# A change to a kernel

A Trainium2 kernel in raw Bass. Each change is traced through the code before it is run; then its result is given, and at the end why.

## The inputs

From the reference program:

~~~python
D_MODEL = 1024
BATCH = 1
SEQ = 256
DEPTH = 2
CHUNK = 64
Q_BLOCK = 128
NORM_EPS = 1e-6
RWKV_HEADS = 8
RWKV_HEAD_DIM = 64
RWKV_WIDTH = RWKV_HEADS * RWKV_HEAD_DIM
DECAY_LORA = 64
ICLR_LORA = 64
GATE_LORA = 128
DECAY_SCALE = math.exp(-0.5)
LNX_EPS = 64e-5
MLA_HEADS = 8
Q_LORA = 384
KV_LORA = 256
QK_NOPE = 64
QK_ROPE = 32
V_HEAD = 64
ROPE_THETA = 10000.0
D_FF = 2816
N_EXPERTS = 8
TOP_K = 2
D_FF_EXPERT = 3584
N_DENSE = (DEPTH + 1) // 2
N_MOE = DEPTH // 2
SHIFT_SIZES = (RWKV_WIDTH, RWKV_WIDTH, RWKV_WIDTH, DECAY_LORA, ICLR_LORA, GATE_LORA)
REST_SIZES = (Q_LORA, KV_LORA, QK_ROPE, D_MODEL, D_MODEL)
SHIFT_WIDTH = sum(SHIFT_SIZES)
IN_WIDTH = SHIFT_WIDTH + sum(REST_SIZES)
HEAD_DIM = 64
A_HEADS = 8
IDX_HEADS = 4
IDX_DIM = 64
TOPK_MAX = 256
B_HEADS = 4
B_VDIM = 2 * HEAD_DIM
D_A = A_HEADS * HEAD_DIM
D_B = B_HEADS * B_VDIM
FFN_HIDDEN = -(-8 * D_MODEL // (3 * 256)) * 256
EPS = 1e-6
DENSE_Q_BLOCK = 128
SPARSE_Q_BLOCK = 32
POS_OFFSET_MAX = 4096
def setup_inputs(seed=0):
    out = dict(first_inputs(seed))
    for name, value in second_inputs(seed + 1).items():
        if name != "x":
            out[name + "_2"] = value
    return out
def setup_inputs(seed=0):
    import zlib
    import numpy as np
    out = dict(_drawn_inputs(seed))
    spreads = {}
    factors = {'a0': 3.275,
     'k_k': 4.222,
     'lnx_g': 3.534,
     'lnx_b': 4.752,
     'q_norm': 7.506,
     'kv_norm': 3.501,
     'router_b': 3.096,
     'a_q_norm_2': 8.0,
     'a_k_norm_2': 8.0,
     'idx_k_norm_2': 3.684,
     'b_q_norm_2': 4.416,
     'b_k_norm_2': 4.991,
     'b_subln_2': 3.488}
    for name, (base, spread) in spreads.items():
        noise = np.random.default_rng([zlib.crc32(name.encode()), seed]).standard_normal(out[name].shape)
        drawn = base * np.exp(spread * noise) if base else spread * noise
        out[name] = __import__('jax').numpy.asarray(drawn.astype(out[name].dtype))
    for name, factor in factors.items():
        out[name] = (out[name] * factor).astype(out[name].dtype)
    return out
~~~

## The kernel

This version passes the check below. Parts that the changes do not touch are left out, as marked.

~~~python
import math
from contextlib import ExitStack
import numpy as np
import concourse.bass as bass
import concourse.mybir as mybir
F32 = mybir.dt.float32
I32 = mybir.dt.int32
ALU = mybir.AluOpType
ACT = mybir.ActivationFunctionType
AX = mybir.AxisListType
P = 128
T = 256
TT = T // P
D = 1024
KD = D // P
# ... lines 16 to 22 left out
SHIFT_M = 14
SHIFT_W = SHIFT_M * P
FF = 2816
FF_E = 3584
EXPERTS = 8
FW = 256
# ... lines 29 to 37 left out
STRIP = 32
# ... lines 39 to 47 left out
LATE = NS * STRIP - 3 * STRIP
FE = 512
CHUNKS_E = FF_E // FE
WIDE = 5
WAYS = 512
# ... lines 53 to 110 left out
    def put(name, a, rows=slice(0, P)):
        at, w = CONST[name]
# ... lines 113 to 154 left out
        self.n, self.pos, self.done, self.per = n, 0, [0] * n, 0
# ... lines 156 to 163 left out
        self.before, self.per = list(self.done), per
# ... lines 165 to 167 left out
        self.done = [b + trips * (d - b) for b, d in zip(self.before, self.done)]
def build(nc, A, out):
    ctx = ExitStack()
    with ctx:
        def sb(name, shape, dt=F32):
            return ctx.enter_context(nc.sbuf_tensor(name, shape, dt))
        def sem(name):
            return ctx.enter_context(nc.semaphore(name))
# ... lines 176 to 179 left out
        ones = sb("ones", [P, P])
# ... lines 181 to 183 left out
        sh = sb("sh", [P, SHIFT_M, T])
        qa = sb("qa", [P, 6, T])
        sg = sb("sg", [P, 16, T])
# ... lines 187 to 191 left out
        gain = sb("gain", [P, 8])
# ... lines 193 to 200 left out
        bank = [ctx.enter_context(nc.psum_tensor(f"bank{i}", [P, 512], F32)) for i in range(NB)]
# ... lines 202 to 208 left out
        silu_ready = sem("silu_ready")
# ... lines 210 to 221 left out
        h_ready = sem("h_ready")
# ... lines 223 to 229 left out
        merged = sem("merged")
        mod_full, mod_summed, mod_copied = sem("mod_full"), sem("mod_summed"), sem("mod_copied")
        c_in, ident_in, cpad_zeroed = sem("c_in"), sem("ident_in"), sem("cpad_zeroed")
        out_stored = sem("out_stored")
        pos_in = sem("pos_in")
# ... lines 235 to 241 stand in the diff
        index_roped = sem("index_roped")
# ... lines 243 to 252 left out
        x_squared, squares_added = sem("x_squared"), sem("squares_added")
# ... lines 254 to 259 left out
        x_ready = sem("x_ready")
# ... lines 261 to 264 left out
        sent, heard, used_banks = {}, {}, {}
        def one(name):
            sent[name] = sent.get(name, 0) + 1
            return 1
        def counts_of(who):
# ... lines 270 to 272 left out
            def next_of(name, per=1):
                k = heard[who, name] = heard.get((who, name), 0) + per
                return k
            def read_out(key):
                b, k, per = used_banks[key]
                return drained[b], count(k + 1, per)
            def full(key):
                b, k, per = used_banks[key]
                return filled[b], count(k + 1, per)
            def stepped():
# ... lines 283 to 288 stand in the diff
            return drained[used_banks[key][0]]
# ... lines 290 to 296 left out
        def c(name, lo=0, hi=None):
            a, w = CONST[name]
            return con[:, a + lo:a + (w if hi is None else hi)]
        def over(ap, n):
            return ap.unsqueeze(1).to_broadcast([ap.shape[0], n, ap.shape[-1]])
        def each(ap, n):
            return ap.unsqueeze(2).to_broadcast([ap.shape[0], ap.shape[-1], n])
        ident, blk = c("ident"), c("blk")
# ... lines 305 to 308 left out
        def col2(l, name, j=0, n=1):
            i = l * V2_ROWS + V2[name] + j
            return pv[:, 2, i:i + n]
# ... lines 312 to 334 left out
        sq = h
# ... lines 336 to 346 left out
        FT = FF // P
        hidden = tiles(0, FT)
# ... lines 349 to 354 left out
        DOWN_PARTS = [(0, 4), (8, 4), (16, 3)]
        UP_UNITS, DOWN_UNITS = 2 * (FF // FW - 1), D // FW
        UNIT_PIECES = UP_UNITS + DOWN_UNITS * len(DOWN_PARTS)
# ... lines 358 to 399 left out
        qk, qkr = tiles(0, 20), tiles(5, 20)
# ... lines 401 to 407 left out
        pb2 = W4[:, 0:1536].rearrange("p (b n) -> p b n", b=4)
# ... lines 409 to 414 stand in the diff
        ahead, expert_of, taken, nth, keyed = (table(EXPERTS, EXPERTS) for _ in range(5))
# ... lines 416 to 435 left out
        def _(pe):
# ... lines 437 to 439 left out
            def mm(o, lhsT, rhs, start=True, stop=True, last=False, skip=False):
                ins = nc.tensor.matmul(o, lhsT, rhs, start=start, stop=stop, skip_group_check=skip)
                if wide_release and not last:
                    ins.then_inc(wide_used[wide_release.pop(0)], 1)
                elif release and not last:
                    ins.then_inc(ring_used[release.pop(0)], 1)
                return ins
            def take(key):
                b, k, per = used_banks[key] = banks.next()
                if k or per:
                    pe.wait_ge(drained[b], count(k, per))
                return bank[b], filled[b]
# ... lines 452 to 473 left out
            def piece(kc, n=None):
                s, k, per = slots.next()
                n = n or 2048 // kc
                pe.wait_ge(ring_loaded[s], count(k + 1, per) * 16)
                return s, (lambda k0, lo, hi: ring[:, s, k0 * n + lo:k0 * n + hi])
            def contract(o, kt, lhs, rhs):
                for k in range(kt):
                    ins = mm(o, lhs(k), rhs(k), k == 0, k == kt - 1, last=k == kt - 1)
                return ins
# ... lines 483 to 547 left out
            def keep_busy(n):
                key = ("warm", warm[0])
                warm[0] += 1
                t, f = take(key)
                for i in range(n):
                    ins = mm(t[:, 0:P], ident, con[:, 0:P], last=i in (0, n - 1))
                    if i == 0:
                        ins.then_inc(f, 1)
                ins.then_inc(reader_of(key), 1)
            def first_norm_sums(tag):
                place = []
                def pair(p):
                    if p == 0:
                        place.extend(take(tag + (0,)))
                    t, f = place
                    pe.wait_ge(x_squared, next_of("x_squared"))
                    for k in (2 * p, 2 * p + 1):
                        ins = mm(t[:, 0:T], ones[:, :], sq[:, k, :], k == 0, k == KD - 1, last=k == KD - 1)
                    if p == 3:
                        ins.then_inc(f, 1)
                return pair
            def zeroed_columns(key, take=take):
                t, f = take(key)
                mm(t[:, 0:TT], zeros, con[:, 0:TT], True, False, skip=True)
                return t, f
            def column_sums(t, k, src, by, final=False):
# ... lines 574 to 581 stand in the diff
                    ins = mm(t[:, a * P:(a + 1) * P], ncol[:, at + a:at + a + 1].to_broadcast([P, P]), ident, last=True)
                ins.then_inc(f, 1)
            def norm_sums(tag, take=take, single=False):
                def pair(p):
# ... lines 586 to 589 left out
                    if single:
                        pe.wait_ge(squares_added, next_of("squares_added"))
# ... lines 592 to 595 left out
                    else:
# ... lines 597 to 599 left out
                        pe.wait_ge(x_squared, next_of("x_squared", 3))
                        column_sums(t, 4, sq, one_)
                        column_sums(t, 5, sq, one_)
                        pe.wait_ge(x_squared, next_of("x_squared"))
                        column_sums(t, 6, sq, one_)
                        pe.wait_ge(x_squared, next_of("x_squared"))
                    column_sums(t, 7, sq, one_, True).then_inc(f, 1)
# ... lines 607 to 618 stand in the diff
                        column_sums(t1, k, sq, c("eps", 0, 1))
                        ins = column_sums(t1, k, sqg, ones[:, 0:1], k == 7)
                    ins.then_inc(f1, 1)
# ... lines 622 to 630 stand in the diff
            def project_tile(tag, kt, src, at, held):
# ... lines 632 to 636 left out
                contract(t[:, 0:T], kt, lambda k: w(k, m * P, m * P + P), lambda k: src[:, k, :]).then_inc(f, 1)
                if m == 16 // kt - 1:
                    release.append(s)
            def project(tag, kt, src, pair=None, parts=None, mods=0):
                def part(at, k):
                    if parts and at == 0:
                        pe.wait_ge(parts, next_of("merged"))
                    return src[:, k, :]
                n = 2048 // kt
                for q in range(D // n):
                    hand_mods(mods_ahead(q) if mods else 0)
                    s, w = piece(kt)
                    for m in range(n // P):
                        at = q * (n // P) + m
                        t, f = take(tag + (at,))
                        contract(t[:, 0:T], kt, lambda k: w(k, m * P, m * P + P), lambda k: part(at, k)).then_inc(f, 1)
                        if pair and at in (2, 4, 6):
                            pair(at // 2 - 1)
                    release.append(s)
                if pair:
                    pair(3)
            def ffn_up(key, first):
                s1, w1 = piece(8)
                s3, w3 = piece(8)
                for m in range(2):
                    t, f = take(key + (m,))
                    for half, w in ((0, w1), (1, w3)):
                        for k in range(KD):
                            moving = normed_h(k) if first and m == half == 0 else h[:, k, :]
                            ins = mm(t[:, half * T:half * T + T], w(k, m * P, m * P + P), moving,
                                     k == 0, k == KD - 1, last=(half == 1 and k == KD - 1))
                    ins.then_inc(f, 1)
                release.extend([s1, s3])
# ... lines 670 to 720 left out
            def hand_mods(n):
# ... lines 722 to 735 stand in the diff
                for n in range(UP_UNITS):
# ... lines 737 to 762 left out
            def combine(m, o):
                for j in range(NJ):
# ... lines 765 to 771 stand in the diff
                        ins = nc.tensor.transpose(t[:, i * P:(i + 1) * P], h[:, g * 4 + i, a * P:(a + 1) * P], ident)
# ... lines 773 to 857 left out
                for m in range(KD):
# ... lines 859 to 864 left out
                    else:
# ... lines 866 to 874 stand in the diff
            nc.tensor.transpose(t[:, 0:KD], c_rows, ident[0:KD, 0:KD]).then_inc(f, 1)
# ... lines 876 to 888 left out
            first = first_norm_sums(("n1", 0))
# ... lines 890 to 901 left out
            for l in range(2):
# ... lines 903 to 1160 left out
                else:
                    pe.wait_ge(router_in, next_of("router_in", 32))
                    t, f = take(("logit_parts",))
                    for k in range(KD):
# ... lines 1165 to 1172 stand in the diff
                    pe.wait_ge(squared, next_of("squared"))
                    sums(("hn", l, g), blk, n, sq2, take_beside)
# ... lines 1175 to 1181 left out
                def between(u):
                    if u == 5:
                        head_sums(0)
                    elif u == 9:
                        head_sums(1)
                    elif u == 11:
                        index_scores()
                    elif u == 13:
                        head_sums(2)
                    elif u == 18:
                        head_sums(3)
# ... lines 1193 to 1198 stand in the diff
                            held[:] = piece(8, 256)
                        s, w = held
                        t, f = take(("gt", l, m))
                        lo = m % 2 * P
                        contract(t[:, 0:T], KD, lambda k: w(k, lo, lo + P), lambda k: h[:, k, :]).then_inc(f, 1)
# ... lines 1204 to 1212 left out
                for _, n, kind in B2_PIECES:
# ... lines 1214 to 1216 left out
                    if kind == "nat":
                        for a in range(TT):
# ... lines 1219 to 1223 left out
                            between(u)
                            u += 1
                        nat += 1
# ... lines 1227 to 1234 stand in the diff
                        u += 1
                        for a in range(TT):
# ... lines 1237 to 1239 left out
                            if a:
# ... lines 1241 to 1251 stand in the diff
                            u += 1
# ... lines 1253 to 1259 left out
                attention(("A", l),
                          lambda u, a: qkr[side(u), u // 2, a * P:(a + 1) * P],
                          lambda u, n: qkr[side(u), 4 + u // 2, 0:n],
                          lambda hd, kt: avn[:, kt, hd * 64:hd * 64 + 64], side, take_beside, beside_a)
                pe.wait_ge(ysub, next_of("ysub"))
# ... lines 1265 to 1281 stand in the diff
            def fn(o, i, f, **kw):
                return nc.scalar.activation(o, i, f, **kw)
            def square_pair(p):
                fn(sq[:, 2 * p:2 * p + 2, :], x[:, 2 * p:2 * p + 2, :], ACT.Square).then_inc(x_squared, one("x_squared"))
# ... lines 1286 to 1376 left out
            def scale_mods(first, last):
                for n in range(first, last):
                    s, uses = mod_at_slot[n]
                    act.wait_ge(ring_loaded[s], uses * 16)
                    for k in range(KD):
# ... lines 1382 to 1391 stand in the diff
                for n in range(UP_UNITS + DOWN_UNITS):
# ... lines 1393 to 1398 stand in the diff
                        act.wait_ge(x_ready, next_of("x_ready"))
                        square_pair(n - UP_UNITS - 1)
                    act.wait_ge(*full(unit + ("a",)))
                    fn(to[:, 7, :], psum_of(unit + ("a",))[:, 0:P], ACT.Copy).then_inc(first_copied, one("first_copied"))
                    if mods:
                        ahead = n + 1 if n + 1 < UP_UNITS else UP_UNITS + len(DOWN_PARTS) * (n + 2 - UP_UNITS) - 1
                        scale_mods(scaled, mods_until(ahead + 2))
                        scaled = mods_until(ahead + 2)
# ... lines 1407 to 1636 left out
            for l in range(2):
                if l:
                    column_roots(("m1", l, 0), 0)
                def head_squares(i):
                    g, n = HN_GROUPS[i]
                    fn(sq2[:, 0:n, :], qk[:, g:g + n, :], ACT.Square).then_inc(squared, one("squared"))
                def head_roots(i):
                    g, n = HN_GROUPS[i]
                    if i:
                        act.wait_ge(headscaled, len(HN_GROUPS) * l + i)
# ... lines 1647 to 1653 stand in the diff
                    elif u == 8:
                        act.wait_ge(*read_out(("tr", l, 14)))
# ... lines 1656 to 1698 left out
                for _, n, kind in B2_PIECES:
# ... lines 1700 to 1709 left out
                    elif kind == "idx":
                        act.wait_ge(*full(("tr", l, 10)))
                        nc.scalar.activation(qk[:, 10, :], psum_of(("tr", l, 10))[:, 0:T], ACT.Copy
                                             ).then_inc(reader_of(("tr", l, 10)), 1)
                        between(u)
                        u += 1
                        for a in range(TT):
# ... lines 1717 to 1719 left out
                            between(u)
# ... lines 1721 to 1726 stand in the diff
                            between(u)
# ... lines 1728 to 1733 left out
                fn(sq2[:, :, :], oB2[:, :, :], ACT.Square).then_inc(squared, one("squared"))
# ... lines 1735 to 1752 stand in the diff
            gates = Turns(1)
            V = nc.vector
            def tt(o, a, b, op):
                return V.tensor_tensor(o, a, b, op)
            def ts(o, a, s1, s2=None, op0=ALU.mult, op1=ALU.add):
                return V.tensor_scalar(o, a, s1, s2, op0, op1) if s2 is not None else V.tensor_scalar(o, a, s1, None, op0)
# ... lines 1759 to 1769 left out
            def rows_of(key):
                rows = key[:-1] + ("rows",)
                dve.wait_ge(*full(rows))
                return psum_of(rows)[:, 0:T]
            def rows_read(key):
# ... lines 1775 to 1781 stand in the diff
                    inverse_columns(key)
# ... lines 1783 to 1790 stand in the diff
                    return
                dve.wait_ge(x_squared, next_of("x_squared", len(tiles) * (2 if p == 1 else 1)))
                for t in tiles:
                    ins = tt(t[:, 0:2, :], t[:, 0:2, :], t[:, 2 * p:2 * p + 2, :], ADD)
                if until == 1:
                    ins.then_inc(squares_added, one("squares_added"))
# ... lines 1797 to 1804 left out
                    next_of("x_squared", more * len(tiles))
# ... lines 1806 to 1829 left out
                def scaled(u):
                    b, st = u % 2, 12 + 2 * (u % 2)
                    dve.wait_ge(*full(tag + ("s", u)))
                    t = psum_of(tag + ("s", u))
                    stt(sm[:, b, :], t[:, 0:384], scale, mask, MUL, ADD).then_inc(reader_of(tag + ("s", u)), 1)
                    dve.wait_ge(*read_out(tag + ("s", u)))
                    V.tensor_reduce(small[:, st:st + 1], sm[:, b, 0:P], AX.X, ALU.max)
                    V.tensor_reduce(small[:, st + 1:st + 2], sm[:, b, P:3 * P], AX.X, ALU.max).then_inc(dve_step, 1)
                    dve.wait_ge(dve_step, stepped())
                    ts(small[:, st:st + 2], small[:, st:st + 2], -1.0).then_inc(scores_max, one("scores_max"))
# ... lines 1840 to 1903 left out
            def add_late(i):
# ... lines 1905 to 1910 left out
                for k in range(KD // 2):
                    scaled = w[:, (k + KD // 2) * T:(k + KD // 2 + 1) * T]
# ... lines 1913 to 1921 left out
            def add_half(n, width):
# ... lines 1923 to 1929 left out
                if width > 256:
                    ins.then_inc(dve_step, 1)
# ... lines 1932 to 1938 stand in the diff
                    half = KD // 2 if n < UP_UNITS else DOWN_PARTS[part][1]
# ... lines 1940 to 2004 left out
# ... lines 2005 to 2012 stand in the diff
                    more = n + 1 < UNIT_PIECES
                    part = mods_until(n + 2) - 1 if mods and mods_after(n + 2) else None
# ... lines 2015 to 2188 left out
            for l in range(2):
# ... lines 2190 to 2463 left out
                for ms in ((0, 1), (2, 3), (4, 5), (6,), (7,)) if l else ():
# ... lines 2465 to 2474 left out
                        dve.wait_ge(dve_step, stepped())
# ... lines 2476 to 2487 stand in the diff
                    by = rows_of(("m1", 0, 0))
# ... lines 2489 to 2495 stand in the diff
                    ins.then_inc(dve_step, 1)
                    rows_read(("nf", 0))
                    dve.wait_ge(dve_step, stepped())
                    dve.wait_ge(*read_out(("lam",)))
                    for b in range(2):
                        tt(small[:, 8 + b:9 + b], small[:, 5 + 2 * b:6 + 2 * b], small[:, 4 + 2 * b:5 + 2 * b], SUB).then_inc(dve_step, 1)
                        dve.wait_ge(dve_step, stepped())
                        ts(small[:, 8 + b:9 + b], small[:, 8 + b:9 + b], -LAM_INIT[b], op0=ADD).then_inc(dve_step, 1)
# ... lines 2504 to 2585 left out
                for m in range(KD):
# ... lines 2587 to 2590 left out
                    tt(tmp2[:, m % 4, :], t[:, 0:T], sg[:, m, :], MUL).then_inc(reader_of(("ua", l, m)), 1)
                    dve.wait_ge(*read_out(("ua", l, m)))
                    tt(mrg2[:, m, :], mrg2[:, m, :], tmp2[:, m % 4, :], ADD).then_inc(merged, one("merged"))
                for m in range(KD):
# ... lines 2595 to 2615 stand in the diff
            slots, wide_until = Turns(SLOTS), {}
            def load(src, kc, n):
                s, k, per = slots.next()
                if k or per:
                    sp_.wait_ge(ring_used[s], k + reg[0] * per if per else k)
                if s in wide_until:
                    sp_.wait_ge(wide_used[s // 2], wide_until.pop(s))
                sp_.dma_start(ring[:, s, 0:kc * n].rearrange("p (c n) -> p c n", c=kc), src).then_inc(ring_loaded[s], 16)
            def rows(w):
# ... lines 2625 to 2640 left out
            def fast_ffn(w1, w3, w2, mods=False):
                def begin_mods(piece_):
                    if mods and mods_after(piece_):
                        next_modulation(mods_after(piece_))
                for q in range(FF // FW):
                    for half, w in enumerate((w1, w3)):
                        load(rows(w)[:, :, q * FW:(q + 1) * FW], KD, FW)
                        begin_mods(2 * q + half)
                for g in range(DOWN_UNITS):
                    for j, (k0, half) in enumerate(DOWN_PARTS):
                        load(rows(w2)[:, k0:k0 + 2 * half, g * FW:(g + 1) * FW], 2 * half, FW)
                        begin_mods(2 + UP_UNITS + g * len(DOWN_PARTS) + j)
            for l in range(2):
# ... lines 2654 to 2677 left out
                else:
                    sp_.wait_ge(ids_ready, next_of("ids_ready"))
                    for n, (kind, i, k) in enumerate(PIECES):
# ... lines 2681 to 2690 left out
                        for r in range(EXPERTS):
                            if kind == "d":
                                row = i * FE + k // 2 * P
                                for to, col in ((n - 1) % WIDE, 0), (n % WIDE, WAYS):
                                    src = A["moe_w2"][0, bass.ds(expert[r], 1), row:row + P, col:col + WAYS]
                                    sp_.dma_start(wide[to][:, r * WAYS:(r + 1) * WAYS], src.rearrange("o p n -> p (o n)")
                                                  ).then_inc(wide_loaded[to], 16)
                            else:
                                to = n % WIDE
                                src = A["moe_w1" if kind == "g" else "moe_w3"][0, bass.ds(expert[r], 1), k * P:(k + 1) * P, i * FE:(i + 1) * FE]
# ... lines 2701 to 2704 left out
            for l in range(2):
# ... lines 2706 to 2708 left out
                matrix(A["w_up_a_2"][l], 4)
# ... lines 2710 to 2715 stand in the diff
                r = src.shape[0] if len(src.shape) == 2 else 1
# ... lines 2717 to 2777 left out
def kernel(**inputs):
# ... lines 2779 to 2784 left out
    for name in _INS + ["consts"]:
        a = constants() if name == "consts" else _np.ascontiguousarray(inputs[name])
        arrays[f"in_{name}_dram"] = a
        A[name] = nc.dram_tensor(f"in_{name}_dram", a.shape, _mybir.dt.from_np(a.dtype), kind="ExternalInput").ap()
# ... lines 2789 to 2792 left out
~~~

## The check

Each version is built for the chip and then run in the instruction-level simulator with its race detector on. The run must end, and the outputs must be finite and agree with the reference within bounds. A version can fail by a data race, a semaphore race, a deadlock, NaN or inf, wrong values, a read of memory that it has not written, or a refusal by the build. The simulator fills memory that was never written with NaN and refuses most reads of bytes that still belong to an earlier tile.

## Change 1, to the kernel above

~~~diff
--- before.py
+++ after.py
@@ -235,7 +235,8 @@
         powers_ready = sem("powers_ready")
         probs = sem("probs")
         qnormed = sem("qnormed")
-        scaled_h = sem("scaled_h")
+        scaled_h, scaled_x = sem("scaled_h"), sem("scaled_x")
+        last_copied = sem("last_copied")
         rooted = sem("rooted")
         inverted = sem("inverted")
         roped = sem("roped")
@@ -283,6 +284,8 @@
                 steps[0] += 1
                 return steps[0]
             return reg, count, next_of, read_out, full, stepped
+        def out_rows(first, a, n):
+            return h[:, 2 * a:2 * a + 2, :].rearrange("p j t -> p (j t)") if n == 4 else h[:, first + a, :]
         def psum_of(key):
             return area[used_banks[key][0]]
         def reader_of(key):
@@ -409,6 +412,7 @@
         oA2, oB2 = tiles(18, 4), tiles(19, 4)
         mrg2, tmp2 = tiles(12, 8), tiles(14, 4)
         xg, sqg = tiles(18, 8), sg[:, 0:8, :]
+        x_scaled, row_scale = sg[:, 8:16, :], sh[:, 12, :]
         picked, placed, unpicked = words(16), words(16), words(16)
         keys, ranks, ids, key_of, left, most, more, need = (words(8) for _ in range(8))
         upto, before, base, nth_at, nth_rank = (words(8) for _ in range(5))
@@ -574,8 +578,9 @@
                 for a in range(TT):
                     ins = mm(t[:, a:a + 1], src[:, k, a * P:(a + 1) * P], by, False, final, last=final, skip=True)
                 return ins
-            def norm_rows(key, at, take=take):
-                keep_busy(2)
+            def norm_rows(key, at, take=take, busy=2):
+                if busy:
+                    keep_busy(busy)
                 pe.wait_ge(inverted, next_of("inverted"))
                 t, f = take(key + ("rows",))
                 for a in range(TT):
@@ -607,12 +612,19 @@
                     norm_rows(tag, 2, take)
                     keep_busy(4 if tag[0] in ("n1", "n2") else 2)
                 return pair
+            def late_norm(key, take, sums):
+                def first():
+                    t, f = zeroed_columns(key + (0,), take)
+                    pe.wait_ge(squares_added, next_of("squares_added"))
+                    for k, squares in sums:
+                        if squares:
+                            pe.wait_ge(x_squared, next_of("x_squared", squares))
+                        ins = column_sums(t, k, sq, ones[:, 0:1], k == 7)
+                    ins.then_inc(f, 1)
+                return first, lambda: norm_rows(key, 2, take, 0)
             def two_norm_sums():
-                def pair(p):
-                    if p < 3:
-                        return
-                    (t0, f0), (t1, f1) = zeroed_columns(("nf", 0)), zeroed_columns(("m1", 0, 0))
-                    keep_busy(8)
+                def first():
+                    (t0, f0), (t1, f1) = [zeroed_columns(key, take_beside) for key in (("nf", 0), ("m1", 0, 0))]
                     pe.wait_ge(squares_added, next_of("squares_added"))
                     for k, squares in ((0, 6), (6, 2), (7, 2)):
                         pe.wait_ge(x_squared, next_of("x_squared", squares))
@@ -622,9 +634,7 @@
                     for k in (0, 6, 7):
                         ins = column_sums(t0, k, sq, ones[:, 0:1], k == 7)
                     ins.then_inc(f0, 1)
-                    norm_rows(("m1", 0), 2)
-                    norm_rows(("nf",), 6)
-                return pair
+                return first, lambda: norm_rows(("m1", 0), 2, take_beside, 0)
             def normed_h(k):
                 pe.wait_ge(h_ready, next_of("h_ready"))
                 return h[:, k, :]
@@ -722,14 +732,55 @@
                 for _ in range(n):
                     s, k, _ = slots.next()
                     mod_at_slot[len(mod_at_slot)] = s, k + 1
-            def fast_ffn(key, rows, pair, mods=False):
+            def first_hidden(key, norm):
+                s1, w1 = piece(8)
+                s3, w3 = piece(8)
+                for m in range(2):
+                    t, f = take(key + (m,))
+                    for half, w in ((0, w1), (1, w3)):
+                        for k in range(KD):
+                            if m == half == 0:
+                                pe.wait_ge(scaled_x, next_of("scaled_x"))
+                            ins = mm(t[:, half * T:half * T + T], w(k, m * P, m * P + P), x_scaled[:, k, :],
+                                     k == 0, k == KD - 1, last=(half == 1 and k == KD - 1))
+                        if m == 0:
+                            if half == 1:
+                                ins.then_inc(f, 1)
+                            norm[half]()
+                    if m:
+                        ins.then_inc(f, 1)
+                release.extend([s1, s3])
+                pe.wait_ge(h_ready, next_of("h_ready", KD))
+            def outs(first, n):
+                pe.wait_ge(x_ready, next_of("x_ready", 2 if n > 2 else 1 if first == 4 else 2))
+                if n == 4:
+                    for a in range(TT):
+                        t, f = take(("out", first, a))
+                        for i in range(4):
+                            ins = nc.tensor.transpose(t[:, i * P:(i + 1) * P], x[:, first + i, a * P:(a + 1) * P], ident)
+                        ins.then_inc(f, 1)
+                else:
+                    t, f = take(("out", first, 0))
+                    for a in range(TT):
+                        for i in range(2):
+                            ins = nc.tensor.transpose(t[:, a * T + i * P:a * T + (i + 1) * P],
+                                                      x[:, first + i, a * P:(a + 1) * P], ident)
+                    ins.then_inc(f, 1)
+            def fast_ffn(key, rows, pair, mods=False, norm=None, final=False):
                 def pass_mods(piece_):
                     hand_mods(mods_after(piece_) if mods else 0)
                 def behind(n):
                     pass_mods(n + 2)
                     if mods and n == UNIT_PIECES - 2:
                         folded_columns()
-                ffn_up(key + (0,), True)
+                    if final and n == UNIT_PIECES - 1 - len(DOWN_PARTS):
+                        outs(0, 4)
+                    elif final and n == UNIT_PIECES - 2:
+                        outs(4, 2)
+                if norm:
+                    first_hidden(key + (0,), norm)
+                else:
+                    ffn_up(key + (0,), True)
                 pass_mods(1)
                 pe.wait_ge(*read_out(rows))
                 summed = next_of("token_sums_ready", 1 + len(DOWN_PARTS)) - len(DOWN_PARTS)
@@ -765,7 +816,7 @@
                     ins = mm(o, y_of(j)[:, m * P:(m + 1) * P], pick_out[:, j, :], j == 0, j == NJ - 1,
                              last=j == NJ - 1, skip=True)
                 return ins
-            def experts(norm):
+            def experts():
                 def turned_tokens(a, g):
                     t, f = take(("hnat", a, g))
                     for i in range(4):
@@ -866,9 +917,6 @@
                         ins = combine(m, accum[:, m, :])
                         if m % 2 or m == KD - 2:
                             ins.then_inc(acc_full, one("acc_full"))
-                    if m in (3, 5, 7):
-                        norm(m // 2 - 1)
-                norm(3)
             pe.wait_ge(ident_in, next_of("ident_in", 16))
             pe.wait_ge(c_in, next_of("c_in", 16))
             t, f = take(("c",))
@@ -1165,8 +1213,9 @@
                         r = slice(STRIP * (k % 4), STRIP * (k % 4 + 1))
                         ins = mm(t[r, 0:T], rt[:, k * STRIP:(k + 1) * STRIP], normed_h(k), k < 4, k >= 4, last=True, skip=True)
                     ins.then_inc(f, 1)
-                    experts(two_norm_sums())
-                pe.wait_ge(x_ready, next_of("x_ready", 5))
+                    experts()
+                if l == 0:
+                    pe.wait_ge(x_ready, next_of("x_ready", 5))
             for l in range(2):
                 def head_sums(i):
                     g, n = HN_GROUPS[i]
@@ -1193,6 +1242,7 @@
                     elif u == 22:
                         head_sums(4)
                 nat, u, held = 0, 0, []
+                norm = late_norm(("m1", 1), take, [(0, 0), (1, 0), (4, 3), (5, 0), (6, 1), (7, 1)]) if l else two_norm_sums()
                 def gate_tiles(tag, hd):
                     for m in GATES_AT[tag][hd + 1]:
                         if m % 2 == 0:
@@ -1227,8 +1277,9 @@
                     elif kind == "idx":
                         t, f = take(("tr", l, 10))
                         for k in range(KD):
+                            hk = normed_h(k)
                             for half in range(2):
-                                ins = mm(t[64 * half:64 * half + 64, 0:T], w(k, 0, 64), h[:, k, :], k == 0, k == KD - 1,
+                                ins = mm(t[64 * half:64 * half + 64, 0:T], w(k, 0, 64), hk, k == 0, k == KD - 1,
                                          last=k == KD - 1, skip=True)
                         ins.then_inc(f, 1)
                         between(u)
@@ -1241,11 +1292,30 @@
                                 release.append(s)
                             between(u)
                             u += 1
+                    elif u == 0:
+                        for m in range(2):
+                            t, f = take(("tr", l, kind + m))
+                            for k in range(KD):
+                                if m == 0:
+                                    pe.wait_ge(scaled_x, next_of("scaled_x"))
+                                elif k == KD // 2:
+                                    norm[1]()
+                                ins = mm(t[:, 0:T], w(k, m * P, m * P + P), x_scaled[:, k, :], k == 0, k == KD - 1,
+                                         last=k == KD - 1)
+                            ins.then_inc(f, 1)
+                            if m == 0:
+                                norm[0]()
+                            else:
+                                release.append(s)
+                            between(u)
+                            u += 1
+                        if l == 0:
+                            norm_rows(("nf",), 6, take_beside, 0)
+                        pe.wait_ge(x_ready, next_of("x_ready", 5))
                     else:
                         for m in range(2):
                             t, f = take(("tr", l, kind + m))
-                            contract(t[:, 0:T], KD, lambda k: w(k, m * P, m * P + P),
-                                     lambda k: h[:, k, :] if u else normed_h(k)).then_inc(f, 1)
+                            contract(t[:, 0:T], KD, lambda k: w(k, m * P, m * P + P), lambda k: h[:, k, :]).then_inc(f, 1)
                             if m:
                                 release.append(s)
                             between(u)
@@ -1265,17 +1335,10 @@
                 project(("ub", l), 4, oB2)
                 pe.wait_ge(*read_out(("A", l, "o", 7)))
                 project(("ua", l), 4, oA2)
-                project(("wo2", l), 8, mrg2, norm_sums(("m2", l), take_beside, True), merged)
-                fast_ffn(("ffn2", l), ("m2", l, "rows"), norm_sums(("m1", 1)) if l == 0 else None)
-                if l == 0:
-                    pe.wait_ge(x_ready, next_of("x_ready", 5))
-            for g in range(2):
-                pe.wait_ge(x_ready, next_of("x_ready", 2))
-                for a in range(TT):
-                    t, f = take(("out", a, g))
-                    for i in range(4):
-                        ins = nc.tensor.transpose(t[:, i * P:(i + 1) * P], x[:, g * 4 + i, a * P:(a + 1) * P], ident)
-                    ins.then_inc(f, 1)
+                project(("wo2", l), 8, mrg2, None, merged)
+                fast_ffn(("ffn2", l), ("m2", l, "rows"), None, False,
+                         late_norm(("m2", l), take_beside, [(0, 0), (6, 4), (7, 1)]), l == 1)
+            outs(6, 2)
         @block.scalar
         def _(act):
             reg, count, next_of, read_out, full, stepped = counts_of("act")
@@ -1382,10 +1445,31 @@
                         w = ring[:, s, k * T:(k + 1) * T]
                         ins = fn(w, w, ACT.Copy, scale=cpad[:, k, 11:12])
                     ins.then_inc(part_scaled, 1)
-            def fast_ffn(key, squares, mods=False):
+            def store(first, a, n):
+                act.dma_start(out[0, a * P:(a + 1) * P, first * P:(first + n) * P], out_rows(first, a, n)).then_inc(out_stored, 16)
+            def outs(first, n):
+                if n == 4:
+                    for a in range(TT):
+                        act.wait_ge(*full(("out", first, a)))
+                        fn(out_rows(first, a, n), psum_of(("out", first, a))[:, 0:n * P], ACT.Copy
+                           ).then_inc(reader_of(("out", first, a)), 1)
+                        act.wait_ge(*read_out(("out", first, a)))
+                        store(first, a, n)
+                else:
+                    act.wait_ge(*full(("out", first, 0)))
+                    fn(h[:, first:first + 2, :].rearrange("p j t -> p (j t)"), psum_of(("out", first, 0)), ACT.Copy
+                       ).then_inc(reader_of(("out", first, 0)), 1)
+                    act.wait_ge(*read_out(("out", first, 0)))
+                    for a in range(TT):
+                        store(first, a, n)
+            def fast_ffn(key, squares, mods=False, norm=False, final=False):
                 for m in range(2):
-                    act.wait_ge(*full(key + (0, m)))
-                    fn(sh[:, m, :], psum_of(key + (0, m))[:, 0:T], ACT.Silu).then_inc(silu_ready, 1)
+                    if norm:
+                        act.wait_ge(*read_out(key + (0, m)))
+                        fn(sh[:, m, :], sh[:, 4 + 2 * m, :], ACT.Silu).then_inc(silu_ready, 1)
+                    else:
+                        act.wait_ge(*full(key + (0, m)))
+                        fn(sh[:, m, :], psum_of(key + (0, m))[:, 0:T], ACT.Silu).then_inc(silu_ready, 1)
                 scaled = mods_until(2)
                 if mods:
                     scale_mods(MODS_EARLY, scaled)
@@ -1393,6 +1477,9 @@
                     unit, to = key + ("unit", n), parts[n % 3]
                     if mods and n == UP_UNITS + DOWN_UNITS - 1:
                         copy_folded()
+                    if final and n == UP_UNITS + DOWN_UNITS - 1:
+                        outs(0, 4)
+                        outs(4, 2)
                     if squares and n > UP_UNITS:
                         if n == UP_UNITS + 1:
                             table_of_roots()
@@ -1647,7 +1734,8 @@
                     root_by_log([(("hn", l, g, j), min(2, n - 2 * j)) for j in range((n + 1) // 2)], rs2, 64, 0)
                 def between(u):
                     if u == 2:
-                        act.wait_ge(*read_out(("tr", l, 10)))
+                        for m in (8, 9, 10):
+                            act.wait_ge(*read_out(("tr", l, m)))
                         head_squares(0)
                     elif u == 5:
                         head_roots(0)
@@ -1721,6 +1809,10 @@
                             u += 1
                     else:
                         for m in range(2):
+                            if kind == 8:
+                                between(u)
+                                u += 1
+                                continue
                             act.wait_ge(*full(("tr", l, kind + m)))
                             nc.scalar.activation(qk[:, kind + m, :], psum_of(("tr", l, kind + m))[:, 0:T], ACT.Copy
                                                  ).then_inc(reader_of(("tr", l, kind + m)), 1)
@@ -1735,18 +1827,13 @@
                 attention(("A", l), beside_a)
                 projected_squares("wo2", l)
                 column_roots(("m2", l, 0), 0)
-                fast_ffn(("ffn2", l), l == 0)
-            next_of("x_ready", 4)
-            for g in range(2):
-                for a in range(TT):
-                    act.wait_ge(*full(("out", a, g)))
-                    nc.scalar.activation(h[:, 2 * (2 * a + g):2 * (2 * a + g) + 2, :].rearrange("p j t -> p (j t)"), psum_of(("out", a, g))[:, 0:512], ACT.Copy
-                                         ).then_inc(reader_of(("out", a, g)), 1)
-                    act.wait_ge(*read_out(("out", a, g)))
-                    act.dma_start(out[0, a * P:(a + 1) * P, g * 512:(g + 1) * 512],
-                                  h[:, 2 * (2 * a + g):2 * (2 * a + g) + 2, :].rearrange("p j t -> p (j t)")
-                                  ).then_inc(out_stored, 16)
-            act.wait_ge(out_stored, 64)
+                fast_ffn(("ffn2", l), l == 0, False, True, l == 1)
+            next_of("x_ready", 5)
+            act.wait_ge(*full(("out", 6, 0)))
+            fn(out_rows(6, 0, 2), psum_of(("out", 6, 0))[:, 0:T], ACT.Copy).then_inc(last_copied, 1)
+            act.wait_ge(last_copied, 1)
+            store(6, 0, 2)
+            act.wait_ge(out_stored, 96)
         @block.vector
         def _(dve):
             reg, count, next_of, read_out, full, stepped = counts_of("dve")
@@ -1775,7 +1862,7 @@
                 rows = key[:-1] + ("rows",)
                 at = 8 if key[0] != "nf" else 10
                 V.tensor_copy(ncol[:, at:at + 1], psum_of(rows)[:, 0:1]).then_inc(reader_of(rows), 1)
-            def full_norm(key, dst, gains, done, name, first=False):
+            def full_norm(key, dst, gains, done, name, first=False, keep=False):
                 if first:
                     by = rs[:, 0, :]
                 else:
@@ -1783,8 +1870,16 @@
                     by = rows_of(key)
                 for j in range(KD):
                     stt(dst[:, j, :], x[:, j, :], gains[:, j:j + 1], by, MUL, MUL).then_inc(done, one(name))
-                if not first:
+                if keep:
+                    keep_rows(key)
+                elif not first:
                     rows_read(key)
+            def keep_rows(key):
+                rows = key[:-1] + ("rows",)
+                V.tensor_copy(row_scale, psum_of(rows)[:, 0:T]).then_inc(reader_of(rows), 1)
+                dve.wait_ge(*read_out(rows))
+            def scaled(m, src, gain):
+                ts(x_scaled[:, m, :], src, gain).then_inc(scaled_x, one("scaled_x"))
             def add_squares(p, both=False, more=1, until=2):
                 tiles = [sq, sqg] if both else [sq]
                 if p == 0 or p > until:
@@ -1932,7 +2027,7 @@
                     halved[0] = stepped()
                 else:
                     ins.then_inc(ring_used[s], 1)
-            def fast_ffn(key, add_to_x, mods=False):
+            def fast_ffn(key, add_to_x, mods=False, norm=False):
                 loaded = {}
                 def weights(n):
                     _, part, _ = unit_of_piece(n)
@@ -2005,8 +2100,16 @@
                 for m in range(2):
                     dve.wait_ge(*full(key + (0, m)))
                     _, k, _ = gates.next()
-                    dve.wait_ge(silu_ready, k + 1)
-                    tt(hidden[:, m, :], psum_of(key + (0, m))[:, T:2 * T], sh[:, m, :], MUL).then_inc(reader_of(key + (0, m)), 1)
+                    t = psum_of(key + (0, m))
+                    if norm:
+                        tt(sh[:, 4 + 2 * m:6 + 2 * m, :], t.rearrange("p (i t) -> p i t", t=T), over(row_scale, 2), MUL
+                           ).then_inc(reader_of(key + (0, m)), 1)
+                        dve.wait_ge(*read_out(key + (0, m)))
+                        dve.wait_ge(silu_ready, k + 1)
+                        tt(hidden[:, m, :], sh[:, 5 + 2 * m, :], sh[:, m, :], MUL)
+                    else:
+                        dve.wait_ge(silu_ready, k + 1)
+                        tt(hidden[:, m, :], t[:, T:2 * T], sh[:, m, :], MUL).then_inc(reader_of(key + (0, m)), 1)
                 before = None
                 for n in range(UNIT_PIECES):
                     u, _, final = unit_of_piece(n)
@@ -2476,12 +2579,20 @@
                     for m in ms:
                         ins = ts(xg[:, m, :], x[:, m, :], col1(0, "norm_final", m))
                     ins.then_inc(x_ready, one("x_ready"))
+                    dve.wait_ge(x_ready, sent["x_ready"])
+                    for m in ms:
+                        scaled(m, xg[:, m, :], col2(0, "attn_norm", m))
                     if ms[-1] in (5, 6):
                         add_squares(ms[-1] - 4, True, 2)
                 dve.wait_ge(x_ready, sent["x_ready"])
             for l in range(2):
+                def first_tiles():
+                    for m in (8, 9):
+                        dve.wait_ge(*full(("tr", l, m)))
+                        tt(qk[:, m, :], psum_of(("tr", l, m))[:, 0:T], row_scale, MUL).then_inc(reader_of(("tr", l, m)), 1)
                 if l:
-                    full_norm(("m1", l, 0), h, col2(l, "attn_norm", 0, 8), h_ready, "h_ready")
+                    full_norm(("m1", l, 0), h, col2(l, "attn_norm", 0, 8), h_ready, "h_ready", keep=True)
+                    first_tiles()
                 else:
                     inverse_columns(("m1", 0, 0))
                     inverse_columns(("nf", 0), 4)
@@ -2489,7 +2600,8 @@
                     for j in range(KD):
                         stt(h[:, j, :], xg[:, j, :], col2(0, "attn_norm", j), by, MUL, MUL
                             ).then_inc(h_ready, one("h_ready"))
-                    rows_read(("m1", 0, 0))
+                    keep_rows(("m1", 0, 0))
+                    first_tiles()
                     by = rows_of(("nf", 0))
                     for j in range(KD):
                         ins = tt(x[:, j, :], xg[:, j, :], by, MUL)
@@ -2595,21 +2707,29 @@
                     dve.wait_ge(*full(("wo2", l, m)))
                     t = psum_of(("wo2", l, m))
                     tt(x[:, m, :], t[:, 0:T], x[:, m, :], ADD).then_inc(reader_of(("wo2", l, m)), 1)
+                    dve.wait_ge(*read_out(("wo2", l, m)))
+                    scaled(m, x[:, m, :], col2(l, "ffn_norm", m))
                     if m in (4, 6):
                         add_squares(m // 2 - 1, more=2)
                 dve.wait_ge(*read_out(("wo2", l, 7)))
-                full_norm(("m2", l, 0), h, col2(l, "ffn_norm", 0, 8), h_ready, "h_ready")
+                full_norm(("m2", l, 0), h, col2(l, "ffn_norm", 0, 8), h_ready, "h_ready", keep=True)
                 dve.wait_ge(h_ready, sent["h_ready"])
                 def add_to_x(g, quarters):
-                    for lo, n in ((0, 1), (1, 1)) if (l, g) == (0, 3) else ((0, 2),):
+                    for lo, n in ((0, 1), (1, 1)) if g == 3 else ((0, 2),):
                         m = 2 * g + lo
                         new = quarters[:, 2 * lo:2 * lo + 2 * n, :].rearrange("p i t -> p (i t)")
                         old = x[:, m:m + n, :].rearrange("p j t -> p (j t)")
                         tt(old, old, new, ADD).then_inc(x_ready, one("x_ready"))
+                    if l == 0:
+                        dve.wait_ge(x_ready, sent["x_ready"])
+                        for m in (2 * g, 2 * g + 1):
+                            scaled(m, x[:, m, :], col2(1, "attn_norm", m))
                     if (l, g) == (0, 2):
                         add_squares(1, until=1)
-                fast_ffn(("ffn2", l), add_to_x)
+                fast_ffn(("ffn2", l), add_to_x, False, True)
                 dve.wait_ge(x_ready, sent["x_ready"])
+            dve.wait_ge(*full(("out", 6, 0)))
+            V.tensor_copy(out_rows(6, 1, 2), psum_of(("out", 6, 0))[:, T:2 * T]).then_inc(last_copied, 1)
         @block.sync
         def _(sp_):
             reg, count, next_of, read_out, full, stepped = counts_of("sp")
@@ -2710,6 +2830,8 @@
                 matrix(A["w_out_2"][l], 8)
                 w = A["w_ffn_in_2"][l]
                 fast_ffn(w[:, 0:FF], w[:, FF:2 * FF], A["w_ffn_out_2"][l])
+            sp_.wait_ge(last_copied, 2)
+            sp_.dma_start(out[0, P:T, 6 * P:8 * P], out_rows(6, 1, 2)).then_inc(out_stored, 16)
         @block.gpsimd
         def _(pool):
             def vector_in(v, row, src, n=P, col=0):
~~~

### Trace

1. The diff in order:
   - Semaphores `scaled_x` and `last_copied` are added, with helper `out_rows` over `h`.
   - `x_scaled = sg[:, 8:16, :]` and `row_scale = sh[:, 12, :]` are named.
   - PE: `norm_rows` gains `busy`; `late_norm`, a split `two_norm_sums`, `first_hidden` and `outs` appear; `experts` loses its norm; the idx piece waits on `h_ready`; the `u == 0` piece multiplies `x_scaled`; the tail becomes `outs(6, 2)`.
   - ACT: `store` and `outs` appear; silu reads `sh[:, 4 + 2 * m, :]`; tiles 8 and 9 are skipped; the tail copies and stores one half-bank, and `out_stored` goes to 96.
   - DVE: `keep_rows`, `scaled` and `first_tiles` appear; the gate product is scaled from PSUM; the tail copies the other half-bank.
   - SP: one last store behind `last_copied`.

2. Does the `x_ready` count on PE still agree? The `l == 0` wait before the second layer of the first pair stays at 5. The MoE end increments once for each of (0,1), (2,3), (4,5), (6,), (7,), which is 5, taken at `u == 0` of l = 0. The first `ffn2` gives 1+1+1+2 = 5, since `g == 3` splits, taken at `u == 0` of l = 1. The last `ffn2` gives 5, taken by `outs` as 2, 1 and 2. The totals agree.

3. `scaled_x`: each producer issues eight increments in order m = 0..7 (MoE end, `wo2`, `add_to_x` of l = 0, `wo2` of l = 1). Each consumer takes eight, one per k, on the first tile only. For k = 0 the first increment suffices, and for k = 7 the eighth. In-order PE issue covers the second tile. The counts match.

4. Can `scaled` overwrite `x_scaled` while PE still reads it? At `wo2`, DVE has already passed `full(("tr", l, 8))` and `full(("tr", l, 9))` in `first_tiles`. In `add_to_x` of l = 0, DVE has passed `full(key + (0, 0))` and `full(key + (0, 1))`. Both signals come from the last matmul of a tile, and the Trainium skill's TensorE page states that matmuls complete in program order. ACT's gate writes into `sg` follow later "gt" matmuls. Those orders hold.

5. `row_scale`: `keep_rows` copies the row bank with an increment of its reader semaphore, then `dve.wait_ge(*read_out(rows))`. `first_tiles` and the gate product read it after that wait. Bytes of `sh[:, 12, :]` used in left-out lines are not decided here.

6. The split norm: on tile 8 PE waits only `scaled_x`, then `norm[0]()` sums the columns. DVE inverts them; `norm[1]()` runs before k = 4 of tile 9 and waits `inverted`. DVE's `full_norm` needs the rows, which PE produces without waiting for tile 8 to be drained. For l = 0 the "nf" rows come after tile 9; DVE reads them after `first_tiles`. No cycle appears in these lines. `late_norm` for "m1", 1 takes 3+1+1 squares, as the removed path did.

7. ACT's tiles 8 and 9: `head_squares(0)` now waits `read_out` for 8, 9 and 10, so DVE's writes of `qk[:, 8]` and `qk[:, 9]` are signalled. The gate product ends with a drained signal before ACT's Silu; DVE waits that same signal before its `silu_ready` wait. Both are closed by a named semaphore.

8. Early outs: `UNIT_PIECES` is 20 + 4·3 = 32, so PE issues `outs(0, 4)` at piece 28 and `outs(4, 2)` at piece 30. ACT takes them at unit 23, after having served unit 22. The x blocks 4 and 5 depend on g = 2, which needs unit 22's copy. ACT is past that copy. No circular wait is visible, though the exact position of `behind` is left out.

9. Store counts: `outs(0, 4)` gives 2, `outs(4, 2)` gives 2, ACT's tail 1, SP 1. Six at 16 make 96, equal to the wait. Shapes: block 4 stores [128, 256] from `h[:, 4 + a, :]`, which the PSUM layout `a * T + i * P` fills.

10. The tail. ACT runs `fn(out_rows(6, 0, 2), psum_of(("out", 6, 0))[:, 0:T], ACT.Copy).then_inc(last_copied, 1)`, then `act.wait_ge(last_copied, 1)`, then `store(6, 0, 2)`. DVE runs `V.tensor_copy(out_rows(6, 1, 2), ...[:, T:2 * T]).then_inc(last_copied, 1)`. Which increment does ACT's wait of 1 mean? Each engine waits only `full(("out", 6, 0))`, and nothing orders the two copies. The semaphore goes 0 to 1 by whichever finishes first. If DVE finishes first, ACT's wait passes on DVE's increment while ACT's own write of `h[:, 6, :]` is in flight, and the DMA reads those bytes. Could ACT's queue order save it? A DMA issue does not wait for the engine's datapath, which is why the wait is written. SP's wait for 2 is sound, because it needs both; ACT's wait for 1 is ambiguous whatever the speeds.

11. The same two copies read one bank at once, columns 0:256 by ACT and 256:512 by DVE, on all four quadrants. The Trainium skill's PSUM page says such pairs collide on the chip, reads against reads included. The former FFN put `silu_ready` between its two readers; here nothing does. Whether the simulator counts two reads as a conflict is not shown.

12. Weighing: the counts and most reuses close. Two things stand open in the tail. The ambiguous wait on `last_copied` is present on every schedule, since two unordered increments can each satisfy it, and it is exactly a semaphore race. The bank collision of two reads comes beside it and is less sure to be reported. The forecast is a failure at the end of the kernel, by a semaphore race on `last_copied`, with the bank conflict as the alternative.

Verdict before the run: it fails with a semaphore race (chance of passing: 12 in 100).

### Result

The version failed with a data race.

~~~text
PsumBankConflict: PSUM bank conflict (core 0): Activation READ(bank2) and the earlier DVE READ(bank2) both use PSUM bank 2, partitions 0-31, and nothing orders them: the earlier instruction is DVE instruction #2632 and engine Activation is only synchronized with DVE instructions through #2631.
Prior Instruction I-21864 : DVE TensorCopy wait:S[filled2]>=235 out=[dt.float32@h_set+1792:[[2048, 128], [1, 256]]] in=[dt.float32@bank2_set+256:[[512, 128], [1, 256]]]  update:S[last_copied]++1
Current Instruction I-16388 : ACT Activation wait:S[filled2]>=235 out=[dt.float32@h_set+1536:[[2048, 128], [1, 256]]] in=[dt.float32@bank2_set:[[512, 128], [1, 256]], 0, 1, 0] func=ActivationFunctionType.Copy  update:S[last_copied]++1
~~~

## Trying a fix

Step 11 found it: DVE's read of `bank2` from column 256 and ACT's from column 0 both wait only `filled2` at 235. A `last_copied` wait of 1 before DVE's copy orders them, and also cures step 10's ambiguous count, since ACT's increment then comes first.

~~~diff
--- before.py
+++ after.py
@@ -2730,4 +2730,5 @@
                 dve.wait_ge(x_ready, sent["x_ready"])
             dve.wait_ge(*full(("out", 6, 0)))
+            dve.wait_ge(last_copied, 1)
             V.tensor_copy(out_rows(6, 1, 2), psum_of(("out", 6, 0))[:, T:2 * T]).then_inc(last_copied, 1)
         @block.sync
~~~

ACT copies and raises `last_copied` to 1; only then does DVE read the bank and raise it to 2. DVE's increment follows the one that ACT's wait counts, so that wait is safe. SP still waits for 2 and the stores still total 96. ACT's copy never waits on DVE's, so no cycle arises. The remaining risk is wrong values or an unordered reuse in left-out lines that this report hid. Chance of passing: 86 in 100.

The patched version passed the check.

The pass confirms that the tail's two reads are now ordered and that the stores still end with agreeing outputs; the patched version was not run on a chip. The added wait cures the conflict and also makes ACT's wait of 1 sound, though no run reported that race by itself. It gives up the overlap of the last two copies, which the change had split over ACT and DVE. Both engines still copy one half each.

## Why change 1 failed

The rule that decides the case is the Trainium skill's on PSUM: two engines may not use one bank and quadrant at once, disjoint columns and reads against reads included. Before the change ACT alone copied every output tile, so its own queue kept the reads of a bank apart. A chip would be harmed if the reads overlap: that page measured ScalarE-read with VectorE-read as `PSUM_COLLISION` with wrong data.

The trace in hindsight. The forecast of a semaphore race was wrong; step 12 went wrong in its ranking. Step 11 had the pair and the rule, but set it lower because "Whether the simulator counts two reads as a conflict is not shown". The rule names reads against reads, and the two reads come before anything that depends on `last_copied`: `act.wait_ge(last_copied, 1)` stands after ACT's copy. That order was in the code.

Step 10's finding is sound as code: two unordered increments could each satisfy the wait of 1. No run reports it, because the failing run ended at the bank conflict.

Step 11's remark that `silu_ready` once ordered the FFN's two readers is right: DVE waited it before its product. Recounted, steps 2, 8 and 9 hold: 5 `x_ready` per round, 32 pieces, six stores making 96.

To carry over. When a change splits the reading of one PSUM tile between ScalarE and VectorE, look for waits that order the two reads, or for separate banks or separate 32-partition quadrants, since disjoint columns do not help. When two faults sit together, put first the one whose instructions run first.
